# Sliding-window attention: units regrouped as two KV heads by two query heads, with the score scaling, mask and row maximum in one vector instruction

A Trainium2 kernel in raw Bass, reviewed for correctness before it was run.

## The reference

~~~python
import math
import jax, jax.numpy as jnp
from jax import lax
import numpy as np
D_MODEL = 1024
BATCH = 1
SEQ = 512
DEPTH = 2
HEAD_DIM = 64
N_Q_HEADS = 16
N_KV_HEADS = 4
Q_PER_KV = N_Q_HEADS // N_KV_HEADS
WINDOW = 128
BLOCK = 128
ROPE_THETA = 10000.0
ATTN_Q_W = N_Q_HEADS * HEAD_DIM
ATTN_KV_W = N_KV_HEADS * HEAD_DIM
CONV_DIM = D_MODEL
CONV_WIDTH = 31
IN_COLS = ATTN_Q_W + 2 * ATTN_KV_W + 2 * CONV_DIM + 2 * D_MODEL
N_KEYS = 128
N_EXPERTS = N_KEYS * N_KEYS
N_RET_HEADS = 8
D_KEY = 256
HALF_KEY = D_KEY // 2
TOPK_HALF = 16
TOPK = 16
PEER_CHUNK = 128
EPS = 1e-6
NEG_INF = -1e30
kernel_name = "hybrid_swa_conformer_peer_adaln"
def rms_norm(x, g):
    xf = x.astype(jnp.float32)
    y = xf * lax.rsqrt(jnp.mean(xf * xf, axis=-1, keepdims=True) + EPS)
    return (y * g.astype(jnp.float32)).astype(x.dtype)
def layer_norm(x, g, b):
    xf = x.astype(jnp.float32)
    mu = jnp.mean(xf, axis=-1, keepdims=True)
    var = jnp.mean(jnp.square(xf - mu), axis=-1, keepdims=True)
    y = (xf - mu) * lax.rsqrt(var + EPS)
    return (y * g.astype(jnp.float32) + b.astype(jnp.float32)).astype(x.dtype)
def rope_tables(positions):
    inv = ROPE_THETA ** (-jnp.arange(0, HEAD_DIM, 2, dtype=jnp.float32) / HEAD_DIM)
    ang = positions.astype(jnp.float32)[..., None] * inv
    return jnp.cos(ang)[:, :, None, :], jnp.sin(ang)[:, :, None, :]
def apply_rope(t, cos, sin):
    t1, t2 = jnp.split(t.astype(jnp.float32), 2, axis=-1)
    return jnp.concatenate([t1 * cos - t2 * sin, t2 * cos + t1 * sin], axis=-1).astype(t.dtype)
def sliding_window_attention(q, k, v, sinks):
    B, S = q.shape[0], q.shape[1]
    nb = S // BLOCK
    qb = q.reshape(B, nb, BLOCK, N_KV_HEADS, Q_PER_KV, HEAD_DIM)
    def band(t):
        tb = t.reshape(B, nb, BLOCK, N_KV_HEADS, HEAD_DIM)
        prev = jnp.concatenate([jnp.zeros_like(tb[:, :1]), tb[:, :-1]], axis=1)
        return jnp.concatenate([prev, tb], axis=2)
    kb, vb = band(k), band(v)
    s = jnp.einsum('bnqgrd,bnkgd->bngrqk', qb, kb).astype(jnp.float32) * (HEAD_DIM ** -0.5)
    qi = jnp.arange(BLOCK)[:, None]
    kj = jnp.arange(2 * BLOCK)[None, :]
    diff = qi + BLOCK - kj
    in_window = (diff >= 0) & (diff < WINDOW)
    key_abs = jnp.arange(nb)[:, None, None] * BLOCK + kj[None] - BLOCK
    mask = in_window[None] & (key_abs >= 0)
    s = jnp.where(mask[None, :, None, None], s, NEG_INF)
    sink = sinks.astype(jnp.float32).reshape(N_KV_HEADS, Q_PER_KV)[None, None, :, :, None, None]
    m = jnp.maximum(jnp.max(s, axis=-1, keepdims=True), sink)
    p = jnp.exp(s - m)
    p = p / (jnp.sum(p, axis=-1, keepdims=True) + jnp.exp(sink - m))
    o = jnp.einsum('bngrqk,bnkgd->bnqgrd', p.astype(vb.dtype), vb)
    return o.reshape(B, S, N_Q_HEADS * HEAD_DIM)
def causal_depthwise_conv(u, w, b):
    y = lax.conv_general_dilated(u, w[:, None, :].astype(u.dtype), window_strides=(1,),
                                 padding=[(CONV_WIDTH - 1, 0)],
                                 dimension_numbers=('NWC', 'WIO', 'NWC'),
                                 feature_group_count=u.shape[-1])
    return y + b.astype(u.dtype)
def hybrid_mixer(h, cos, sin, w_in, q_norm_g, k_norm_g, sinks, w_o_attn,
                 conv_w, conv_b, conv_ln_g, conv_ln_b, w_o_conv, w_out):
    B, S, _ = h.shape
    z = h @ w_in
    cuts = [ATTN_Q_W, ATTN_Q_W + ATTN_KV_W, ATTN_Q_W + 2 * ATTN_KV_W,
            ATTN_Q_W + 2 * ATTN_KV_W + 2 * CONV_DIM]
    q, k, v, glu, gates = jnp.split(z, cuts, axis=-1)
    q = apply_rope(rms_norm(q.reshape(B, S, N_Q_HEADS, HEAD_DIM), q_norm_g), cos, sin)
    k = apply_rope(rms_norm(k.reshape(B, S, N_KV_HEADS, HEAD_DIM), k_norm_g), cos, sin)
    v = v.reshape(B, S, N_KV_HEADS, HEAD_DIM)
    attn = sliding_window_attention(q, k, v, sinks) @ w_o_attn
    ga, gb = jnp.split(glu, 2, axis=-1)
    u = ga * jax.nn.sigmoid(gb)
    u = causal_depthwise_conv(u, conv_w, conv_b)
    u = jax.nn.silu(layer_norm(u, conv_ln_g, conv_ln_b))
    conv = u @ w_o_conv
    g_attn, g_conv = jnp.split(gates, 2, axis=-1)
    merged = jax.nn.sigmoid(g_attn) * attn + jax.nn.sigmoid(g_conv) * conv
    return merged @ w_out
def peer(h, w_query, sub_keys, u_tab, v_tab):
    B, S, D = h.shape
    T = B * S
    xt = h.reshape(T, D)
    q = (xt @ w_query).reshape(T, N_RET_HEADS, 2, HALF_KEY)
    s = jnp.einsum('thpd,hpnd->thpn', q, sub_keys).astype(jnp.float32)
    s_half, i_half = lax.top_k(s, TOPK_HALF)
    cand_s = (s_half[:, :, 0, :, None] + s_half[:, :, 1, None, :]).reshape(T, N_RET_HEADS, TOPK_HALF * TOPK_HALF)
    cand_i = (i_half[:, :, 0, :, None] * N_KEYS + i_half[:, :, 1, None, :]).reshape(T, N_RET_HEADS, TOPK_HALF * TOPK_HALF)
    top_s, pos = lax.top_k(cand_s, TOPK)
    ids = jnp.take_along_axis(cand_i, pos, axis=-1)
    gates = jax.nn.softmax(top_s, axis=-1)
    def chunk(args):
        xc, idc, gc = args
        a = jax.nn.gelu(jnp.einsum('chkd,cd->chk', u_tab[idc], xc).astype(jnp.float32), approximate=False)
        coef = (gc * a).astype(xc.dtype)
        return jnp.einsum('chk,chkd->cd', coef, v_tab[idc])
    nc = T // PEER_CHUNK
    y = lax.map(chunk, (xt.reshape(nc, PEER_CHUNK, D),
                        ids.reshape(nc, PEER_CHUNK, N_RET_HEADS, TOPK),
                        gates.reshape(nc, PEER_CHUNK, N_RET_HEADS, TOPK)))
    return y.reshape(B, S, D)
def setup_inputs(seed: int = 0) -> dict:
    key = jax.random.key(seed)
    ks = jax.random.split(key, 24)
    f32 = jnp.float32
    D = D_MODEL
    def nrm(k, shape, scale):
        return jax.random.normal(k, shape, f32) * scale
    x = jax.random.normal(ks[0], (BATCH, SEQ, D), f32)
    c = jax.random.normal(ks[1], (BATCH, D), f32)
    offset = jax.random.randint(ks[2], (BATCH, 1), 0, 1024, dtype=jnp.int32)
    positions = (jnp.arange(SEQ, dtype=jnp.int32)[None, :] + offset).astype(jnp.int32)
    return {
        "x": x,
        "c": c,
        "positions": positions,
        "ada_w": nrm(ks[3], (DEPTH, D, 6 * D), 0.5 * D ** -0.5),
        "ada_b": nrm(ks[4], (DEPTH, 6 * D), 0.01),
        "norm_mix_g": 1.0 + nrm(ks[5], (DEPTH, D), 0.05),
        "w_in": nrm(ks[6], (DEPTH, D, IN_COLS), D ** -0.5),
        "q_norm_g": 1.0 + nrm(ks[7], (DEPTH, HEAD_DIM), 0.05),
        "k_norm_g": 1.0 + nrm(ks[8], (DEPTH, HEAD_DIM), 0.05),
        "attn_sinks": nrm(ks[9], (DEPTH, N_Q_HEADS), 0.5),
        "w_o_attn": nrm(ks[10], (DEPTH, ATTN_Q_W, D), ATTN_Q_W ** -0.5),
        "conv_w": nrm(ks[11], (DEPTH, CONV_WIDTH, CONV_DIM), CONV_WIDTH ** -0.5),
        "conv_b": nrm(ks[12], (DEPTH, CONV_DIM), 0.01),
        "conv_ln_g": 1.0 + nrm(ks[13], (DEPTH, CONV_DIM), 0.05),
        "conv_ln_b": nrm(ks[14], (DEPTH, CONV_DIM), 0.01),
        "w_o_conv": nrm(ks[15], (DEPTH, CONV_DIM, D), CONV_DIM ** -0.5),
        "w_out": nrm(ks[16], (DEPTH, D, D), D ** -0.5),
        "norm_ffn_g": 1.0 + nrm(ks[17], (DEPTH, D), 0.05),
        "peer_w_query": nrm(ks[18], (DEPTH, D, N_RET_HEADS * D_KEY), D ** -0.5),
        "peer_sub_keys": nrm(ks[19], (DEPTH, N_RET_HEADS, 2, N_KEYS, HALF_KEY), HALF_KEY ** -0.5),
        "peer_u": nrm(ks[20], (DEPTH, N_EXPERTS, D), D ** -0.5),
        "peer_v": nrm(ks[21], (DEPTH, N_EXPERTS, D), 0.5),
    }
def reference(x, c, positions, ada_w, ada_b, norm_mix_g, w_in, q_norm_g, k_norm_g, attn_sinks,
              w_o_attn, conv_w, conv_b, conv_ln_g, conv_ln_b, w_o_conv, w_out, norm_ffn_g,
              peer_w_query, peer_sub_keys, peer_u, peer_v):
    cos, sin = rope_tables(positions)
    c_act = jax.nn.silu(c)
    for l in range(DEPTH):
        mod = c_act @ ada_w[l] + ada_b[l]
        sh1, sc1, g1, sh2, sc2, g2 = [m[:, None, :] for m in jnp.split(mod, 6, axis=-1)]
        h = rms_norm(x, norm_mix_g[l]) * (1.0 + sc1) + sh1
        x = x + g1 * hybrid_mixer(h, cos, sin, w_in[l], q_norm_g[l], k_norm_g[l], attn_sinks[l],
                                  w_o_attn[l], conv_w[l], conv_b[l], conv_ln_g[l], conv_ln_b[l],
                                  w_o_conv[l], w_out[l])
        h = rms_norm(x, norm_ffn_g[l]) * (1.0 + sc2) + sh2
        x = x + g2 * peer(h, peer_w_query[l], peer_sub_keys[l], peer_u[l], peer_v[l])
    return x
_drawn_inputs = setup_inputs
def setup_inputs(seed=0):
    import zlib
    import numpy as np
    out = dict(_drawn_inputs(seed))
    spreads = {}
    factors = {'ada_b': 3.225,
     'norm_mix_g': 3.809,
     'q_norm_g': 8.0,
     'k_norm_g': 8.0,
     'attn_sinks': 8.0,
     'conv_b': 8.0,
     'conv_ln_g': 3.986,
     'conv_ln_b': 8.0}
    for name, (base, spread) in spreads.items():
        noise = np.random.default_rng([zlib.crc32(name.encode()), seed]).standard_normal(out[name].shape)
        drawn = base * np.exp(spread * noise) if base else spread * noise
        out[name] = __import__('jax').numpy.asarray(drawn.astype(out[name].dtype))
    for name, factor in factors.items():
        out[name] = (out[name] * factor).astype(out[name].dtype)
    return out
~~~

## The kernel before

This version passed the check below.

Parts that the change does not touch are left out, as marked.

~~~python
from contextlib import ExitStack
import numpy as np
import concourse.bass as bass
from concourse import mybir
F32 = mybir.dt.float32
F32R = mybir.dt.float32r
F16 = mybir.dt.float16
U32 = mybir.dt.uint32
I32 = mybir.dt.int32
ALU = mybir.AluOpType
ACT = mybir.ActivationFunctionType
AX = mybir.AxisListType.X
P = 128
DEPTH, D, T = 2, 1024, 512
C = D // P
HEAD, NKV, R = 64, 4, 4
NB = T // P
TAPS = 31
PAD = TAPS - 1
NKEYS = 128
RH, TOPK = 8, 16
EPS = 1e-6
LOWEST = -3.0e38
EARLY = 2
FIRST_GATES = 4
ND = T - P
NBD = NB - 1
GROUP = 8
GROUPS = ND // GROUP
U_ROUTE = 40
C_FIRST, C_TILES = 43, 75
HALF = 64
HALF_GROUPS = HALF // GROUP
STORED = ND // HALF - 2
NS = STORED * HALF
PARTS = 8
PART = NKEYS // PARTS
EXP_TILES = (8, 16, 24, 33)
SLOTS = 4
GATHER_TILE = 20
ADA_ALL = 6 * C
ADA_1 = 2 * C
ADA_2 = 6 * C
LN_STEPS = 2 * C
PAIRS = ((0, 3, TOPK), (3, TOPK, 4))
CAND = sum((a1 - a0) * b for a0, a1, b in PAIRS)
ROW4 = PAIRS[1][0] * TOPK // 4 - PAIRS[1][0]
DOTS_FIRST, DOTS_BY_GROUP = 4, 114
GATE_UP = 32768.0
TOP_STEPS = RH * 45 + NB * 65 + 2
I_K, I_V, I_Q = 2 * EARLY, 2 * EARLY + 2, 2 * EARLY + 4
I_GLU = I_Q + C - 2 * EARLY
I_AG = 28
I_AO = I_AG + FIRST_GATES
I_AP = I_AO + FIRST_GATES
I_CG = 44
I_CP = I_CG + 2 * FIRST_GATES
I_OUT = 60
I_QRY = 68
I_U = 84
I_W = I_U + NKEYS
NT = I_W + NKEYS
NE = I_W
O_GN = 0
O_CW = O_GN + 2 * C
O_CB = O_CW + C * TAPS
O_LG = O_CB + C
O_LB = O_LG + C
O_QG = O_LB + C
O_KG = O_QG + 1
O_SK = O_KG + 1
O_AB = O_SK + NKV * R
O_UB = O_AB + 6 * C
O_VB = O_UB + 1
PL = O_VB + 1
UNITS = NB * NKV
EARLY_TAPS = (0, 0, 0, 0, 5, 4, 3, 2, 2, 2, 2, 3, 3, 3, 3, 3)
UNIT_TAPS = (7, 7, 7, 6) + (8,) * (UNITS - 4)
GATE_TAPS = 7
ADDED = {5: (1, 2, 3, 4), 6: (5,)}
MIDDLE_LOADS = {54: (0, 1), 56: (2, 3), 58: (4, 5, 6), 60: (7, 8, 9, 10), 62: (11, 12, 13, 14),
                64: (15, 16, 17, 18), 66: (19, 20, 21, 22), 67: (23,), 69: (24, 25, 26), 71: (27,),
                76: (28,), 78: (29,), 80: (30,), 82: (31,)}
MIDDLE_USES = {53: (0, 1, 2), 55: (3, 4, 5, 6), 57: (7, 8, 9, 10), 59: (11, 12, 13, 14),
               60: (15, 16), 61: (17, 18), 62: (19, 20), 63: (21, 22), 64: (23,),
               70: (24,), 72: (25,), 74: (26,), 76: (27,), 78: (28,), 80: (29,), 82: (30,), 84: (31,)}
def gate_tile(c):
    return 2 * c if c < EARLY else I_GLU + 2 * c
def unit(u):
    p, n, half = u // (2 * NB), u // 2 % NB, u % 2
    return n, 2 * p + half, p, half, half * HEAD
def own(n):
    return P if n == 0 else 0
def group_tile(g):
    return C_FIRST + g * C_TILES // GROUPS
K_ID, K_MEAN, K_BLK, K_PERM, K_IOTA, K_MASK, K_INV, K_EPS, K_EPSK, K_EPSQ = 0, 128, 256, 384, 512, 640, 896, 897, 898, 899
NCON = 900
MAGIC = 12582912.0
PI = float(np.float32(3.1415925))
TP1 = 6.28125
TP2 = float(np.float32(0.00193500518798828125))
TP3 = float(2 * np.pi - TP1 - TP2)
def constants():
    k = np.arange(P)
    con = np.zeros((P, NCON), np.float32)
    con[:, K_ID:K_ID + P] = np.eye(P)
    con[:, K_MEAN:K_MEAN + P] = 1.0 / D
    con[:, K_BLK:K_BLK + P] = (k[:, None] // HEAD == k[None] // HEAD)
    half = HEAD // 2
    for m in range(P):
        if m % HEAD < half:
            con[m + half, K_PERM + m] = -1.0
# ... lines 113 to 124 left out
def build_trunk(nc, stream, u_rows, ada, params_d, keys_d, con_d, x_d, c_d, pos_d, c_scr, g_scr, out_d):
    with ExitStack() as ctx:
# ... lines 127 to 129 left out
        def sem(name):
            return ctx.enter_context(nc.semaphore(name))
# ... lines 132 to 175 left out
        KB = 1024
# ... lines 177 to 242 left out
        ps = ctx.enter_context(nc.psum_tensor("ps", [P, 8, 512], F32))
# ... lines 244 to 359 left out
        def _(sp):
# ... lines 361 to 372 left out
            with sp.Fori(0, DEPTH) as l:
# ... lines 374 to 416 left out
                for j in (4, 5):
                    load_cg(j % 4, j, l * (NKEYS + 4) + j + 1)
                def w_loads(r, k0=0, k1=32, rows=True):
                    for k in range(k0, k1):
                        load(k % 4, l * NT + I_W + 32 * r + k + 4)
# ... lines 422 to 440 left out
        def _(pool):
            nc.gpsimd.memset(spare[:, 20:21], 0.0).then_inc(room, 1)
            nc.gpsimd.memset(spare[:, 15:20], 0.0).then_inc(lo_done, 4)
            pool.wait_ge(lo_done, 4)
            with pool.Fori(0, DEPTH) as l:
                def low(s, g):
                    high = pool.snap(g + 1)
                    pool.wait_ge(hi_done, high)
                    nc.gpsimd.tensor_tensor(w_lo[:, s], raw[:, s], w_hi[:, s].bitcast(F32),
                                            ALU.subtract).then_inc(lo_done, 1)
                pool.wait_ge(hhi_done, 2 * l * C + 1)
                nc.gpsimd.tensor_tensor(spare[:, 19:20], spare[:, 17:18], spare[:, 18:19], ALU.add)
# ... lines 453 to 470 left out
                for n in range(SLOTS, 2 * P):
                    pool.wait_ge(room, l * (2 * P - SLOTS) + n - SLOTS + 1)
                    pool.wait_ge(row_used, l * 2 * P + n + 1)
                    nc.gpsimd.tensor_tensor(spare[:, 16:17], spare[:, 17:18], spare[:, 18:19], ALU.add).then_inc(room, 1)
                    gather(n)
        @block.tensor
        def _(pe):
# ... lines 478 to 487 left out
            with pe.Fori(0, DEPTH) as l:
# ... lines 489 to 532 left out
                def feature_sum(k):
                    pe.wait_ge(qsq, l * 10 + k + 1)
                    if k < 2:
                        mm = nc.tensor.matmul(ps[:, 7 - 4 * k], con[:, K_BLK:K_BLK + P], sq[:, k % 2], start=True, stop=True)
                    else:
                        p, r = (k - 2) // R, (k - 2) % R
                        for n in range(NB):
                            col = 2 * NB * R * p + 2 * R * n + 2 * r
                            mm = nc.tensor.matmul(ps[:, 7 - 2 * p, col:col + 2], sq[:, k % 2, n * P:(n + 1) * P],
                                                  con[:, K_BLK:K_BLK + P:HEAD], start=True, stop=True)
                    mm.then_inc(qss, 1)
                def rotate(k):
                    if k < 2:
                        pe.wait_ge(qn, l * 2 + k + 1)
                    else:
                        pe.wait_ge(bank_read[k % 2], read_no(I_Q + k - 2))
                    if k >= 2:
                        pe.wait_ge(qa, l * 10 + k - 1)
                    nc.tensor.matmul(ps[:, 4 + 2 * (k % 2)], con[:, K_PERM:K_PERM + P], qg[:, k % 2],
                                     start=True, stop=True).then_inc(rot, 1)
                def scores(u):
                    n, g, p, half, lo64 = unit(u)
                    if u == 0:
                        pe.wait_ge(qrope, l * 10 + 2 + R)
                        pe.wait_ge(v_ev, l * 2 + 2)
                    if u == UNITS // 2:
                        pe.wait_ge(qrope, l * 10 + 10)
                    if u >= 1:
                        pe.wait_ge(s_msk, l * UNITS + u)
                    for r in range(R):
                        mm = nc.tensor.matmul(ps[:, 2 + r // 2, (r % 2) * 256 + own(n):(r % 2) * 256 + 256],
                                              qT[lo64:lo64 + HEAD, p * R + r, n * P:(n + 1) * P],
                                              kT[lo64:lo64 + HEAD, p, n * P + own(n):(n + 2) * P],
                                              start=True, stop=True)
                    mm.then_inc(s_mm, 1)
                def turned(u):
                    pe.wait_ge(a_nrm, l * UNITS + u + 1)
                    if u >= 1:
                        pe.wait_ge(p_ev, l * 2 * UNITS + 2 * u)
                    if u == 0:
                        pe.wait_ge(qa, l * 10 + 9)
                        pe.wait_ge(rq_done, l * 2 + 2)
                    alone = unit(u)[0] == 0
                    for kb in range(int(alone), 2):
                        for r in range(R):
                            mm = nc.tensor.transpose(ps[:, 4 + kb, r * P:(r + 1) * P],
                                                     scores_sb[u % 2][:, r, kb * P:(kb + 1) * P], ident)
                        mm.then_inc(p_tr, 1 + alone)
                def values(u):
                    n, g, p, half, lo64 = unit(u)
                    if u == 0:
                        pe.wait_ge(qa, l * 10 + 10)
                    if u >= 1:
                        pe.wait_ge(o_lod, l * UNITS + u)
                    for kb in range(int(n == 0), 2):
                        pe.wait_ge(p_ev, l * 2 * UNITS + 2 * u + kb + 1)
                        mm = nc.tensor.matmul(ps[lo64:lo64 + HEAD, 6], vn[:, n + kb, g * HEAD:(g + 1) * HEAD],
                                              pT[:, kb].rearrange("k r q -> k (r q)"),
                                              start=kb == int(n == 0), stop=kb == 1)
                    mm.then_inc(o_mm, 1)
                first_pair(0, h_hi, h_lo, (hhi_done, 2 * l * C), (h_ready, 2 * l * C))
                for i in range(2, I_Q + C):
                    proj(i, h_hi, h_lo)
                    if i in (I_K + 1, I_K + 2):
                        feature_sum(i - I_K - 1)
                    if i in (I_K + 3, I_K + 4):
                        rotate(i - I_K - 3)
                    if i == I_Q + 1:
                        pe.wait_ge(qrt, l * 2 + 2)
                        for p in range(2):
                            pe.wait_ge(bank_read[p], read_no(I_V + p))
                        for n in range(NB):
                            for p in range(2):
                                cols = slice(2 * P * (n % 2) + P * p, 2 * P * (n % 2) + P * (p + 1))
                                mm = nc.tensor.transpose(ps[:, 2 + n // 2, cols], vT[:, p, n * P:(n + 1) * P], ident)
                        mm.then_inc(v_tr, 1)
                    if i >= I_Q + 1:
                        feature_sum(i - I_Q + 1)
                        rotate(i - I_Q + 1)
                    if i == I_Q + C - 2:
# ... lines 613 to 627 left out
                def channel_sum(c):
                    pe.wait_ge(conv_step, l * C * TAPS + (c // 2 + 1) * 2 * TAPS)
                    nc.tensor.matmul(ps[:, 7], mean, yT[:, c], start=c == 0, stop=c == C - 1).then_inc(ln_mm, 1)
                pe.wait_ge(o_lod, l * UNITS + UNITS)
                for i in range(I_AO, I_AP):
# ... lines 633 to 641 left out
                for c in range(5):
                    if c < 4:
                        pe.wait_ge(ln_sq, l * C + c + 1)
                    else:
                        pe.wait_ge(ln_sum, 3 * l + 3)
                    nc.tensor.matmul(ps[:, 6], mean, x_squares[:, c], start=c == 0, stop=c == 4).then_inc(ln_mm, 1)
                proj(I_CG + 3, h_hi, h_lo)
                first_pair(I_CG + FIRST_GATES, n_hi, n_lo, (ln_hi, l * C), (ln_lo, l * C))
# ... lines 650 to 657 left out
                pe.wait_ge(sq_done, l * C + C)
                token_sums(7, x_squares[:, C - 1], False, True).then_inc(sq_used, 1)
                spread(6, 2 * l + 1)
                def half_scores(hp):
# ... lines 662 to 714 left out
                W_ORDER = tuple(range(2, C)) + (0, 1)
                def experts(s, j, g, first, last):
                    pe.wait_ge(cf_ready, j + 5)
                    pe.wait_ge(lo_done, g + 5)
                    for c in range(C) if last else W_ORDER:
# ... lines 720 to 724 left out
                        if last:
                            if c == C - 1:
                                mm.then_inc(tile_done, 1)
                            if c == 0:
                                pe.wait_ge(row_used, (l + 1) * 2 * P + 4)
                            nc.tensor.transpose(ps[:, c, 0:P], y_sp[:, c * P:(c + 1) * P], ident).then_inc(y_tr, 1)
                    if not last:
                        mm.then_inc(tile_done, 1)
# ... lines 733 to 751 left out
        def _(act):
            act.wait_ge(c_in, 16)
            nc.scalar.activation(cact[:], cact[:], ACT.Silu).then_inc(c_silu, 1)
            for k, dst in enumerate((sinT, cosT)):
                act.wait_ge(rope_sin, 2 * k + 1)
                nc.scalar.activation(dst[:], turn[:], ACT.Sin).then_inc(rope_sin, 1)
            act.wait_ge(rope_in, 32)
            nc.scalar.copy(ident_r[:], ident).then_inc(id_r, 1)
            def root_table():
                nc.scalar.activation(spare[:, 30:31], eps, ACT.Sqrt)
# ... lines 762 to 768 left out
            for i in range(2):
                act.wait_ge(loaded[i], 16)
                nc.scalar.copy(w_hi[:, i], raw[:, i]).then_inc(hi_done, 1)
            with act.Fori(0, DEPTH) as l:
                def read_no(i):
                    return l * (NE // 2) + i // 2 + 2
                def high(s, g):
                    nc.scalar.copy(w_hi[:, s], raw[:, s]).then_inc(hi_done, 1)
                def high_at(i):
                    act.wait_ge(loaded[i % 4], (l * (NT // 4) + i // 4 + 1) * 16)
# ... lines 779 to 785 left out
                def modulated(w):
                    act.wait_ge(lay, 3 * l + w + 2)
                    for c in range(C):
# ... lines 789 to 794 left out
                        act.wait_ge(hs_done, n + 1)
                        nc.scalar.copy(h_hi[:, c], hs[:, c % 2]).then_inc(hhi_done, 1)
                act.wait_ge(sqx_used, l + 1)
                token_root(0)
                modulated(0)
                def sigmoid(tile, dst, buffer_read):
                    act.wait_ge(bank_read[1], buffer_read)
                    act.wait_ge(tile_done, l * NT + tile + 5)
                    nc.scalar.activation(dst, ps[:, 0], ACT.Sigmoid).then_inc(bank_read[0], 1)
                def key_root(k):
                    act.wait_ge(qss, l * 10 + k + 1)
                    nc.scalar.activation(hs[:, k], ps[:, 7 - 4 * k], ACT.Sqrt, scale=1.0 / HEAD, bias=eps_k).then_inc(qrt, 1)
                def query_root(p):
                    act.wait_ge(qss, l * 10 + 2 + R * (p + 1))
                    cols = slice(2 * NB * R * p, 2 * NB * R * (p + 1))
                    nc.scalar.activation(rq[:, p], ps[:, 7 - 2 * p, cols], ACT.Sqrt, bias=eps_q).then_inc(rq_in, 1)
                def probs(u):
                    sc, sm = scores_sb[u % 2][:, :, own(unit(u)[0]):], st[:, u % 2]
                    act.wait_ge(a_den, 3 * (l * UNITS + u) + 1)
                    act.wait_ge(a_neg, l * UNITS + u + 1)
                    for r in range(R):
                        nc.scalar.activation(sc[:, r], sc[:, r], ACT.Exp, bias=sm[:, 1, r:r + 1],
                                             accum_out=sm[:, 2, r:r + 1])
                    nc.scalar.activation(sm[:, 4], sm[:, 3], ACT.Exp).then_inc(a_exp, 1)
                def normalise(u):
                    sc = scores_sb[u % 2][:, :, own(unit(u)[0]):]
                    act.wait_ge(a_den, 3 * (l * UNITS + u) + 3)
                    for r in range(R):
                        ins = nc.scalar.mul(sc[:, r], sc[:, r], st[:, u % 2, 5, r:r + 1])
                    ins.then_inc(a_nrm, 1)
                def attended_high(u):
                    n, g, p, half, lo64 = unit(u)
                    act.wait_ge(o_mm, l * UNITS + u + 1)
                    nc.scalar.copy(o_hi[lo64:lo64 + HEAD, p * R:(p + 1) * R, n * P:(n + 1) * P],
                                   ps[lo64:lo64 + HEAD, 6].rearrange("f (r q) -> f r q", r=R)).then_inc(o_hid, 1)
                for i in range(I_Q + C):
                    high_at(i + 2)
                    b = i % 2
                    if i < I_K:
                        if b == 0:
                            act.wait_ge(tile_done, l * NT + i + 5)
                            nc.scalar.activation(sg[:, i // 2], ps[:, 0], ACT.Sigmoid).then_inc(bank_read[0], 1)
                    elif I_V <= i < I_Q:
                        act.wait_ge(tile_done, l * NT + i + 5)
                        nc.scalar.copy(vT[:, i - I_V], ps[:, b]).then_inc(bank_read[b], 1)
                        key_root(i - I_V)
                    else:
                        k = i - I_K if i < I_V else i - I_Q + 2
                        act.wait_ge(tile_done, l * NT + i + 5)
                        if k >= 2:
                            act.wait_ge(qss, l * 10 + k - 1)
                        nc.scalar.activation(sq[:, k % 2], ps[:, b], ACT.Square).then_inc(qsq, 1)
                        if k >= 2:
                            act.wait_ge(qa, l * 10 + k - 1)
                        gain = lp[:, O_KG:O_KG + 1] if k < 2 else lp[:, O_QG:O_QG + 1]
                        nc.scalar.mul(qg[:, k % 2], ps[:, b], gain).then_inc(bank_read[b], 1)
# ... lines 851 to 861 left out
                for u in range(UNITS):
# ... lines 863 to 877 left out
                    if not alone:
                        act.wait_ge(p_tr, l * 2 * UNITS + 2 * u + 1)
                        nc.scalar.copy(pT[:, 0], ps[:, 4].rearrange("k (r q) -> k r q", r=R)).then_inc(p_ev, 1)
                    act.wait_ge(p_tr, l * 2 * UNITS + 2 * u + 2)
                    nc.scalar.copy(pT[:, 1], ps[:, 5].rearrange("k (r q) -> k r q", r=R)).then_inc(p_ev, 1 + alone)
                    high_at(I_Q + C + u + 2)
                    if u + 1 < UNITS:
# ... lines 885 to 906 left out
                def late_gate_read(m):
                    act.wait_ge(tile_done, l * NT + I_CG + m + 5)
                    nc.scalar.copy(cgate[:, m], ps[:, m % 2]).then_inc(bank_read[m % 2], 1)
                high_at(I_CG + 2)
                first_gate(0)
# ... lines 912 to 920 left out
                for c in range(C):
# ... lines 922 to 924 left out
                    nc.scalar.activation(hs[:, c % 2], hx[:, c % 2], ACT.Silu, scale=lp[:, O_LG + c:O_LG + c + 1],
                                         bias=lp[:, O_LB + c:O_LB + c + 1]).then_inc(ln_silu, 1)
                    act.wait_ge(ln_silu, l * C + c + 1)
                    nc.scalar.copy(n_hi[:, c], hs[:, c % 2]).then_inc(ln_hi, 1)
                    if c < 2:
                        late_gate_read(2 + c)
# ... lines 931 to 933 left out
                for m in range(C):
# ... lines 935 to 940 left out
                    act.wait_ge(mrg, l * C + m + 1)
                    nc.scalar.copy(o_hi[:, m], hx[:, m % 2]).then_inc(mrg_hi, 1)
                def updated_square(c):
                    act.wait_ge(bank_read[c % 2], read_no(I_OUT + c))
# ... lines 945 to 958 left out
                def half_scores_in(hp):
                    act.wait_ge(r_mm, l * 16 + hp + 1)
                    if hp >= 8:
                        act.wait_ge(s_read, l * 8 + hp // 2 - 3)
                    nc.scalar.copy(S_ring[:, hp % 8], ps[:, 2 + hp % 4].rearrange("t (b n) -> t b n", b=NB)).then_inc(r_ev, 1)
                for i in range(I_QRY, I_U):
                    high_at(i + 2)
                    act.wait_ge(tile_done, l * NT + i + 5)
                    nc.scalar.copy(qk[:, i % 4], ps[:, i % 2]).then_inc(bank_read[i % 2], 1)
                    if i > I_QRY:
                        half_scores_in(i - 1 - I_QRY)
# ... lines 970 to 993 left out
                while u < NKEYS:
                    u_tile(u)
                    while g < GROUPS and group_tile(g) == u:
                        hb = g // HALF_GROUPS
                        if g % HALF_GROUPS == 0:
                            act.wait_ge(c_st, (l * STORED + max(hb - 1, 0)) * 16 * PARTS + 64)
                        for q in range(2):
                            n, tok = 2 * g + q, (GROUP * g + 4 * q) % HALF
# ... lines 1002 to 1005 left out
                        if g == GROUPS:
                            nc.scalar.copy(st[:, 0, 4], st[:, 0, 3]).then_inc(cg_free, 4)
                    u += 1
                def coef_high(s, r):
                    act.wait_ge(tile_done, l * NT + I_W + 4 * r + s + 1)
                    act.wait_ge(cg_free, l * (NKEYS + 4) + 4 * r + s + 5)
                    nc.scalar.copy(cf_hi[s][:], coef[:, s % 2]).then_inc(cf_hid, 1)
                coef_high(0, 0)
                act.wait_ge(row_used, l * 2 * P + P + 4)
# ... lines 1015 to 1034 left out
        def _(dve):
            starts = [(bank_read[0], 1), (bank_read[1], 1), (g_st[0], 16), (g_st[1], 16), (tile_done, 4),
                      (c_mm, 4), (c_ev, 4), (cf_ready, 4), (c_st, 64), (row_used, 4), (ada_in[3], 32), (mod_step, 1), (mod_add, 1), (x_upd, C), (primed, 1)]
            for n, (counter, start) in enumerate(starts):
                nc.vector.memset(spare[:, n:n + 1], 0.0).then_inc(counter, start)
            dve.wait_ge(rope_in, 32)
            nc.vector.tensor_copy(numbers[:], iota.rearrange("k (n o) -> k n o", o=1).broadcast_to([P, P, 2])).then_inc(numbered, 1)
            steps = [0]
            def step(ins):
                steps[0] += 1
                ins.then_inc(rope_step, 1)
                dve.wait_ge(rope_step, steps[0])
            step(nc.vector.tensor_copy(ang[:], pos_i[:]))
            step(nc.vector.tensor_scalar(ang[:], ang[:], con[:, K_INV:K_INV + 1], None, ALU.mult))
            for k in range(2):
# ... lines 1050 to 1060 left out
                step(nc.vector.tensor_scalar(turn[:], turn[:], 0.5 * np.pi * k, None, ALU.add))
                nc.vector.tensor_scalar(turn[:], turn[:], PI, -PI, ALU.min, ALU.max).then_inc(rope_sin, 1)
            def modulate(row, total):
                nc.vector.tensor_tensor_reduce(out=row, in0=row, in1=cact[:], scale=1.0, scalar=0.0,
                                               op0=ALU.mult, op1=ALU.add, accum_out=total).then_inc(mod_step, 1)
            def parameters(layer):
                nc.vector.tensor_copy(lp[:], params[:, layer].rearrange("p o n -> p (o n)")).then_inc(lay, 1)
            def sum_squares():
                for n, c in enumerate((3, 5)):
# ... lines 1070 to 1077 left out
            def first_low(i):
                dve.wait_ge(hi_done, i + 1)
                nc.vector.tensor_tensor(w_lo[:, i], raw[:, i], w_hi[:, i].bitcast(F32), ALU.subtract).then_inc(lo_done, 1)
            dve.wait_ge(numbered, 1)
            dve.wait_ge(c_silu, 1)
# ... lines 1083 to 1104 left out
            with dve.Fori(0, DEPTH) as l:
                def w_low(i):
                    dve.wait_ge(hi_done, l * NT + i + 1)
                    nc.vector.tensor_tensor(w_lo[:, i % 4], raw[:, i % 4], w_hi[:, i % 4].bitcast(F32),
                                            ALU.subtract).then_inc(lo_done, 1)
                def inverse_roots(k):
                    dve.wait_ge(rt_done, k + 1)
# ... lines 1112 to 1116 left out
                def norm(w):
                    n = 2 * l + w
                    def h_low(c):
                        dve.wait_ge(hhi_done, n * C + c + 1)
                        nc.vector.tensor_tensor(h_lo[:, c], hs[:, c % 2], h_hi[:, c].bitcast(F32),
                                                ALU.subtract).then_inc(h_ready, 1)
                    inverse_roots(2 * l + w)
                    dve.wait_ge(rs_wide, 2 * l + w + 1)
# ... lines 1125 to 1152 left out
                def query_scale(p):
                    dve.wait_ge(rq_in, l * 2 + p + 1)
                    nc.vector.reciprocal(rq[:, p], rq[:, p]).then_inc(rq_done, 1)
                def middle_rows(tile):
                    for k in MIDDLE_USES.get(tile, ()):
# ... lines 1158 to 1162 left out
                    dve.wait_ge(bank_read[0], read_no(tile))
                    dve.wait_ge(tile_done, l * NT + tile + 1 + 5)
                    nc.vector.tensor_tensor(uT[:, c, PAD:PAD + T], ps[:, 1], sg[:, c % 2],
                                            ALU.mult).then_inc(bank_read[1], 1)
                tapped = [0]
                def taps(count):
                    for nth in range(tapped[0], min(tapped[0] + count, C * TAPS)):
                        c, k = 2 * (nth // (2 * TAPS)) + nth % 2, nth // 2 % TAPS
                        weight = lp[:, O_CW + TAPS * c + k:O_CW + TAPS * c + k + 1]
                        if k == 0:
                            dve.wait_ge(pad0, l + 1)
                            dve.wait_ge(bank_read[1], read_no(gate_tile(c) + 1))
                            ins = nc.vector.tensor_scalar(yT[:, c], uT[:, c, 0:T], weight, lp[:, O_CB + c:O_CB + c + 1],
                                                          ALU.mult, ALU.add)
                        else:
                            dve.wait_ge(conv_step, l * C * TAPS + nth - 1)
                            ins = nc.vector.scalar_tensor_tensor(out=yT[:, c], in0=uT[:, c, k:k + T], scalar=weight,
                                                                 in1=yT[:, c], op0=ALU.mult, op1=ALU.add)
                        ins.then_inc(conv_step, 1)
                    tapped[0] = min(tapped[0] + count, C * TAPS)
                def masked(u):
                    n, g, p, half, lo64 = unit(u)
                    sc, sm = scores_sb[u % 2][:, :, own(n):], st[:, u % 2]
                    mask = con[:, K_MASK + own(n):K_MASK + 256]
                    sink = lp[:, O_SK + g * R:O_SK + (g + 1) * R]
                    k = l * UNITS + u + 1
                    dve.wait_ge(rq_done, l * 2 + p + 1)
                    dve.wait_ge(s_mm, k)
                    if u == 1:
                        dve.wait_ge(qss, l * 10 + 10)
                    if u >= 2:
                        dve.wait_ge(p_tr, l * 2 * UNITS + 2 * u - 2)
                    for r in range(R):
                        col = 2 * R * n + 2 * r + half
                        ins = nc.vector.scalar_tensor_tensor(
                            out=sc[:, r], in0=ps[:, 2 + r // 2, (r % 2) * 256 + own(n):(r % 2) * 256 + 256],
                            scalar=rq[:, p, col:col + 1], in1=mask, op0=ALU.mult, op1=ALU.add)
                    ins.then_inc(s_msk, 1)
                    dve.wait_ge(s_msk, k)
                    nc.vector.tensor_reduce(sm[:, 0], sc, AX, ALU.max).then_inc(a_max, 1)
                    dve.wait_ge(a_max, 2 * (l * UNITS + u) + 1)
                    nc.vector.tensor_tensor(sm[:, 5], sm[:, 0], sink, ALU.max).then_inc(a_max, 1)
                    dve.wait_ge(a_max, 2 * (l * UNITS + u) + 2)
                    nc.vector.tensor_tensor(sm[:, 3], sink, sm[:, 5], ALU.subtract).then_inc(a_den, 1)
                    nc.vector.tensor_scalar(sm[:, 1], sm[:, 5], -1.0, None, ALU.mult).then_inc(a_neg, 1)
                def shares(u):
                    sm = st[:, u % 2]
                    dve.wait_ge(a_exp, l * UNITS + u + 1)
                    nc.vector.tensor_tensor(sm[:, 0], sm[:, 2], sm[:, 4], ALU.add).then_inc(a_den, 1)
                    dve.wait_ge(a_den, 3 * (l * UNITS + u) + 2)
                    nc.vector.reciprocal(sm[:, 5], sm[:, 0]).then_inc(a_den, 1)
                def attended_low(u):
                    n, g, p, half, lo64 = unit(u)
                    dve.wait_ge(o_hid, l * UNITS + u + 1)
                    dst = (slice(lo64, lo64 + HEAD), slice(p * R, (p + 1) * R), slice(n * P, (n + 1) * P))
                    nc.vector.tensor_tensor(o_lo[dst], ps[lo64:lo64 + HEAD, 6].rearrange("f (r q) -> f r q", r=R),
                                            o_hi[dst].bitcast(F32), ALU.subtract).then_inc(o_lod, 1)
                for i in range(I_Q + C):
                    w_low(i + 2)
                    if i < I_K and i % 2 == 1:
                        gated(i // 2)
                    if I_V <= i < I_Q:
                        key_scale(i - I_V)
                    if I_Q <= i < I_Q + 2:
                        roped(i - I_Q)
                    if i >= I_Q + 2:
                        roped(i - I_Q)
                    if i == I_Q + C - 1:
                        query_scale(0)
                        masked(0)
                    taps(EARLY_TAPS[i])
                roped(8)
                shares(0)
                query_scale(1)
                masked(1)
                roped(9)
                for u in range(UNITS):
# ... lines 1240 to 1254 left out
                def attn_gated(m, tile, gate):
                    dve.wait_ge(tile_done, l * NT + tile + 5)
                    nc.vector.tensor_tensor(qT[:, m], ps[:, tile % 2], gate, ALU.mult).then_inc(bank_read[tile % 2], 1)
                for i in range(I_AO, I_CG):
                    taps(GATE_TAPS)
# ... lines 1260 to 1271 left out
                for c in range(C):
                    nc.vector.tensor_tensor(yT[:, c], yT[:, c], ps[:, 7], ALU.subtract).then_inc(ln_step, 1)
                    if c == 2:
                        w_low(I_CG + 3)
# ... lines 1276 to 1286 left out
                def conv_low(c):
                    dve.wait_ge(ln_hi, l * C + c + 1)
                    nc.vector.tensor_tensor(n_lo[:, c], hs[:, c % 2], n_hi[:, c].bitcast(F32),
                                            ALU.subtract).then_inc(ln_lo, 1)
                for c in range(C):
                    if c >= 2:
# ... lines 1293 to 1297 left out
                for m in range(C):
# ... lines 1299 to 1316 left out
                    dve.wait_ge(bank_read[b], read_no(i))
                    nc.vector.tensor_tensor(hx[:, m % 2], hx[:, m % 2], qT[:, m], ALU.add).then_inc(mrg, 1)
                    middle_rows(i) if m < C - 1 else None
                    dve.wait_ge(mrg_hi, l * C + m + 1)
                    nc.vector.tensor_tensor(o_lo[:, m], hx[:, m % 2], o_hi[:, m].bitcast(F32),
                                            ALU.subtract).then_inc(mrg_lo, 1)
                middle_rows(I_OUT - 1)
                dve.wait_ge(mod_step, l * ADA_ALL + ADA_1 + C + 1)
# ... lines 1325 to 1353 left out
                dots = [0]
                def mark(ins):
                    count[0] += 1
                    ins.then_inc(top_step, 1)
                def settle():
                    dve.wait_ge(top_step, l * TOP_STEPS + count[0])
                def guard():
                    mark(nc.vector.memset(spare[:, 0:1], 0.0))
                def dot():
# ... lines 1363 to 1366 left out
                    nc.vector.tensor_tensor_reduce(out=row, in0=row, in1=h_tok[:, :, 0:P], scale=1.0, scalar=0.0,
                                                   op0=ALU.mult, op1=ALU.add,
                                                   accum_out=a_sp[:, n:n + 1]).then_inc(row_used, 1)
                def top16(segments, last_read=None):
                    def found(r8):
# ... lines 1372 to 1386 left out
                for b in range(RH):
# ... lines 1388 to 1391 left out
                    settle()
                    nc.vector.memset(spare[:, 21 + b:22 + b], 0.0).then_inc(s_read, 1)
                    middle_rows(I_QRY + 2 * b + 2)
                dve.wait_ge(mod_step, l * ADA_ALL + ADA_ALL + 1)
                nc.vector.tensor_tensor(md[:, 5 * C:6 * C], md[:, 5 * C:6 * C], lp[:, O_AB + 5 * C:O_AB + 6 * C],
                                        ALU.add).then_inc(mod_sum, 1)
                for tt in range(NB):
# ... lines 1399 to 1419 left out
                    nc.vector.tensor_tensor(t16[:], t16[:], esum[:, 0].rearrange("t (h o) -> t h o", o=1)
                                            .broadcast_to([P, RH, TOPK]), ALU.subtract).then_inc(g_exp, 1)
                    mark(nc.vector.tensor_copy(parts[:, 0:2], shifted[:, 0:2]))
                    settle()
# ... lines 1424 to 1465 left out
                    if tt >= 1:
                        ins.then_inc(rt_ready, 1)
                assert count[0] == TOP_STEPS, count[0]
                def u_low(u):
                    dve.wait_ge(hi_done, l * NT + I_U + u + 1)
                    nc.vector.tensor_tensor(w_lo[:, u % 4], raw[:, u % 4], w_hi[:, u % 4].bitcast(F32),
                                            ALU.subtract).then_inc(lo_done, 1)
                dve.wait_ge(lo_done, l * NT + I_U + U_ROUTE + 4)
                u_low(U_ROUTE)
# ... lines 1475 to 1483 left out
                for tt in range(1, NB):
# ... lines 1485 to 1489 left out
                    nc.vector.scalar_tensor_tensor(out=gate_lo[:, cols], in0=gate, scalar=GATE_UP, in1=gate_hi[:, cols],
                                                   op0=ALU.mult, op1=ALU.subtract).then_inc(rt_ev, 1)
                dve.wait_ge(rt_ev, (l + 1) * NBD)
                cube = [P, GROUP // 2, NKEYS, 2]
# ... lines 1494 to 1528 left out
                def mixed_low(k, r):
                    dve.wait_ge(cf_hid, l * NKEYS + 4 * r + k + 1)
                    nc.vector.tensor_tensor(cf_lo[k % 4][:], coef[:, k % 2], cf_hi[k % 4][:].bitcast(F32),
                                            ALU.subtract).then_inc(cf_ready, 1)
                def weight_low(k, r):
                    dve.wait_ge(hi_done, l * NT + I_W + 4 * r + k + 1)
# ... lines 1535 to 1586 left out
_OUT = [((1, T, D), "float32")]
def lay_tiles(w):
    return w.reshape(C, P, -1, P).transpose(2, 1, 0, 3)
def kernel(**inputs):
# ... lines 1591 to 1613 left out
    params = np.concatenate([
# ... lines 1615 to 1617 left out
        np.tile(a["q_norm_g"], (1, 2)).T[:, :, None], np.tile(a["k_norm_g"], (1, 2)).T[:, :, None],
# ... lines 1619 to 1634 left out
    aps = [nc.dram_tensor(k, v.shape, mybir.dt.from_np(v.dtype), kind="ExternalInput").ap() for k, v in arrays.items()]
    c_scr = nc.dram_tensor("c_scratch", (STORED, P, NKEYS, HALF), F32).ap()
    g_scr = nc.dram_tensor("gelu_scratch", (NKEYS, P, ND), F32).ap()
    out = nc.dram_tensor("trunk_out", (P, C, T), F32, kind="ExternalOutput").ap()
# ... lines 1639 to 1643 left out
~~~

## The change

Each attention unit used to cover one KV head with four query heads, using half the rows or columns of the PE array. A unit now covers both KV heads of a pair with two query heads each, so neighbouring score matmuls use different row halves of the array and neighbouring value matmuls different column halves. The attended output then fills all 128 partitions with half the columns, which shortens its evacuation. On the vector engine, `tensor_tensor_reduce` adds the mask, applies the inverse query norm and yields the row maximum, replacing a separate reduction and one semaphore step.

~~~diff
--- before.py
+++ after.py
@@ -86,10 +86,10 @@
                70: (24,), 72: (25,), 74: (26,), 76: (27,), 78: (28,), 80: (29,), 82: (30,), 84: (31,)}
 def gate_tile(c):
     return 2 * c if c < EARLY else I_GLU + 2 * c
 def unit(u):
-    p, n, half = u // (2 * NB), u // 2 % NB, u % 2
-    return n, 2 * p + half, p, half, half * HEAD
+    p, n, pair = u // (2 * NB), u // 2 % NB, u % 2
+    return n, p, pair
 def own(n):
     return P if n == 0 else 0
 def group_tile(g):
     return C_FIRST + g * C_TILES // GROUPS
@@ -550,21 +550,23 @@
                         pe.wait_ge(qa, l * 10 + k - 1)
                     nc.tensor.matmul(ps[:, 4 + 2 * (k % 2)], con[:, K_PERM:K_PERM + P], qg[:, k % 2],
                                      start=True, stop=True).then_inc(rot, 1)
                 def scores(u):
-                    n, g, p, half, lo64 = unit(u)
+                    n, p, pair = unit(u)
                     if u == 0:
                         pe.wait_ge(qrope, l * 10 + 2 + R)
                         pe.wait_ge(v_ev, l * 2 + 2)
                     if u == UNITS // 2:
                         pe.wait_ge(qrope, l * 10 + 10)
                     if u >= 1:
                         pe.wait_ge(s_msk, l * UNITS + u)
-                    for r in range(R):
-                        mm = nc.tensor.matmul(ps[:, 2 + r // 2, (r % 2) * 256 + own(n):(r % 2) * 256 + 256],
-                                              qT[lo64:lo64 + HEAD, p * R + r, n * P:(n + 1) * P],
-                                              kT[lo64:lo64 + HEAD, p, n * P + own(n):(n + 2) * P],
-                                              start=True, stop=True)
+                    for q in range(2):
+                        for half in range(2):
+                            rows64 = slice(half * HEAD, (half + 1) * HEAD)
+                            mm = nc.tensor.matmul(ps[:, 2 + half, q * 256 + own(n):q * 256 + 256],
+                                                  qT[rows64, p * R + 2 * pair + q, n * P:(n + 1) * P],
+                                                  kT[rows64, p, n * P + own(n):(n + 2) * P],
+                                                  start=True, stop=True)
                     mm.then_inc(s_mm, 1)
                 def turned(u):
                     pe.wait_ge(a_nrm, l * UNITS + u + 1)
                     if u >= 1:
@@ -578,18 +580,20 @@
                             mm = nc.tensor.transpose(ps[:, 4 + kb, r * P:(r + 1) * P],
                                                      scores_sb[u % 2][:, r, kb * P:(kb + 1) * P], ident)
                         mm.then_inc(p_tr, 1 + alone)
                 def values(u):
-                    n, g, p, half, lo64 = unit(u)
+                    n, p, pair = unit(u)
                     if u == 0:
                         pe.wait_ge(qa, l * 10 + 10)
                     if u >= 1:
                         pe.wait_ge(o_lod, l * UNITS + u)
                     for kb in range(int(n == 0), 2):
                         pe.wait_ge(p_ev, l * 2 * UNITS + 2 * u + kb + 1)
-                        mm = nc.tensor.matmul(ps[lo64:lo64 + HEAD, 6], vn[:, n + kb, g * HEAD:(g + 1) * HEAD],
-                                              pT[:, kb].rearrange("k r q -> k (r q)"),
-                                              start=kb == int(n == 0), stop=kb == 1)
+                        for half in range(2):
+                            head = (2 * p + half) * HEAD
+                            mm = nc.tensor.matmul(ps[half * HEAD:(half + 1) * HEAD, 6, 0:2 * P], vn[:, n + kb, head:head + HEAD],
+                                                  pT[:, kb, 2 * half:2 * half + 2].rearrange("k r q -> k (r q)"),
+                                                  start=kb == int(n == 0), stop=kb == 1)
                     mm.then_inc(o_mm, 1)
                 first_pair(0, h_hi, h_lo, (hhi_done, 2 * l * C), (h_ready, 2 * l * C))
                 for i in range(2, I_Q + C):
                     proj(i, h_hi, h_lo)
@@ -822,12 +826,13 @@
                     for r in range(R):
                         ins = nc.scalar.mul(sc[:, r], sc[:, r], st[:, u % 2, 5, r:r + 1])
                     ins.then_inc(a_nrm, 1)
                 def attended_high(u):
-                    n, g, p, half, lo64 = unit(u)
+                    n, p, pair = unit(u)
+                    c = p * R + 2 * pair
                     act.wait_ge(o_mm, l * UNITS + u + 1)
-                    nc.scalar.copy(o_hi[lo64:lo64 + HEAD, p * R:(p + 1) * R, n * P:(n + 1) * P],
-                                   ps[lo64:lo64 + HEAD, 6].rearrange("f (r q) -> f r q", r=R)).then_inc(o_hid, 1)
+                    nc.scalar.copy(o_hi[:, c:c + 2, n * P:(n + 1) * P],
+                                   ps[:, 6, 0:2 * P].rearrange("f (r q) -> f r q", r=2)).then_inc(o_hid, 1)
                 for i in range(I_Q + C):
                     high_at(i + 2)
                     b = i % 2
                     if i < I_K:
@@ -1180,43 +1185,46 @@
                                                                  in1=yT[:, c], op0=ALU.mult, op1=ALU.add)
                         ins.then_inc(conv_step, 1)
                     tapped[0] = min(tapped[0] + count, C * TAPS)
                 def masked(u):
-                    n, g, p, half, lo64 = unit(u)
+                    n, p, pair = unit(u)
                     sc, sm = scores_sb[u % 2][:, :, own(n):], st[:, u % 2]
                     mask = con[:, K_MASK + own(n):K_MASK + 256]
-                    sink = lp[:, O_SK + g * R:O_SK + (g + 1) * R]
+                    two = lambda x: x.rearrange("q (h r) -> q h r", h=2)
+                    sink = two(lp[:, O_SK + 2 * p * R:O_SK + 2 * (p + 1) * R])[:, :, 2 * pair:2 * pair + 2]
                     k = l * UNITS + u + 1
                     dve.wait_ge(rq_done, l * 2 + p + 1)
                     dve.wait_ge(s_mm, k)
                     if u == 1:
                         dve.wait_ge(qss, l * 10 + 10)
                     if u >= 2:
                         dve.wait_ge(p_tr, l * 2 * UNITS + 2 * u - 2)
-                    for r in range(R):
-                        col = 2 * R * n + 2 * r + half
-                        ins = nc.vector.scalar_tensor_tensor(
-                            out=sc[:, r], in0=ps[:, 2 + r // 2, (r % 2) * 256 + own(n):(r % 2) * 256 + 256],
-                            scalar=rq[:, p, col:col + 1], in1=mask, op0=ALU.mult, op1=ALU.add)
+                    nc.vector.memset(spare[:, 0:1], 0.0)
+                    for s in range(R):
+                        half, q = s // 2, s % 2
+                        col = 2 * R * n + 2 * (2 * pair + q) + half
+                        ins = nc.vector.tensor_tensor_reduce(
+                            out=sc[:, s], in0=ps[:, 2 + half, q * 256 + own(n):q * 256 + 256], in1=mask,
+                            scale=rq[:, p, col:col + 1], scalar=LOWEST, op0=ALU.add, op1=ALU.max,
+                            accum_out=sm[:, 0, s:s + 1])
                     ins.then_inc(s_msk, 1)
                     dve.wait_ge(s_msk, k)
-                    nc.vector.tensor_reduce(sm[:, 0], sc, AX, ALU.max).then_inc(a_max, 1)
-                    dve.wait_ge(a_max, 2 * (l * UNITS + u) + 1)
-                    nc.vector.tensor_tensor(sm[:, 5], sm[:, 0], sink, ALU.max).then_inc(a_max, 1)
-                    dve.wait_ge(a_max, 2 * (l * UNITS + u) + 2)
-                    nc.vector.tensor_tensor(sm[:, 3], sink, sm[:, 5], ALU.subtract).then_inc(a_den, 1)
+                    nc.vector.tensor_tensor(two(sm[:, 5]), two(sm[:, 0]), sink, ALU.max).then_inc(a_max, 1)
+                    dve.wait_ge(a_max, l * UNITS + u + 1)
+                    nc.vector.tensor_tensor(two(sm[:, 3]), sink, two(sm[:, 5]), ALU.subtract).then_inc(a_den, 1)
                     nc.vector.tensor_scalar(sm[:, 1], sm[:, 5], -1.0, None, ALU.mult).then_inc(a_neg, 1)
                 def shares(u):
                     sm = st[:, u % 2]
                     dve.wait_ge(a_exp, l * UNITS + u + 1)
                     nc.vector.tensor_tensor(sm[:, 0], sm[:, 2], sm[:, 4], ALU.add).then_inc(a_den, 1)
                     dve.wait_ge(a_den, 3 * (l * UNITS + u) + 2)
                     nc.vector.reciprocal(sm[:, 5], sm[:, 0]).then_inc(a_den, 1)
                 def attended_low(u):
-                    n, g, p, half, lo64 = unit(u)
+                    n, p, pair = unit(u)
+                    c = p * R + 2 * pair
                     dve.wait_ge(o_hid, l * UNITS + u + 1)
-                    dst = (slice(lo64, lo64 + HEAD), slice(p * R, (p + 1) * R), slice(n * P, (n + 1) * P))
-                    nc.vector.tensor_tensor(o_lo[dst], ps[lo64:lo64 + HEAD, 6].rearrange("f (r q) -> f r q", r=R),
+                    dst = (slice(0, P), slice(c, c + 2), slice(n * P, (n + 1) * P))
+                    nc.vector.tensor_tensor(o_lo[dst], ps[:, 6, 0:2 * P].rearrange("f (r q) -> f r q", r=2),
                                             o_hi[dst].bitcast(F32), ALU.subtract).then_inc(o_lod, 1)
                 for i in range(I_Q + C):
                     w_low(i + 2)
                     if i < I_K and i % 2 == 1:
~~~

## The check

The check is the build for the chip, then a run in the instruction-level simulator with its race detector on. The run must end, and the outputs must be finite and agree with the reference within bounds. The ways it can end:

A. it passes
B. a data race: two accesses to the same memory (SBUF, PSUM or DRAM) that nothing orders, a PSUM bank conflict among them
C. a semaphore race: a wait that different increments can meet, or an increment or clear that is not ordered with a wait and can change what the wait sees
D. deadlock or hang: instructions wait on each other for ever, whether the build finds the cycle, the simulator stops, or the run times out
E. NaN or inf turns up in an output or on the way
F. wrong values: finite, but they differ from the reference by more than the check allows
G. a read of memory that was never written or still holds another tile's data, or an access out of bounds
H. the build refuses the kernel: no space, an operand or instruction that the hardware rules do not allow, or a check of the builder such as low-precision accumulation
I. the chip stops the program with an error

## The review, before the run

**New vector instruction (least trust).** `tensor_tensor_reduce` now takes a `[P, 1]` access pattern as `scale`, with `op0=ALU.add`, `op1=ALU.max` and `scalar=LOWEST`. The visible older uses (`modulate` and `dot`) have `scale=1.0`, mult and add, so they settle neither the pointer form nor the place where the scale applies.
- Inside the window the mask should be 0, so `(s + 0) * rq` and `s * rq + 0` agree.
- Outside it, the mask may be multiplied by `rq`, about 1/sqrt(sum of q²). With `norm_mix_g` near 3.8 that sum is several hundred or more, so `rq` is a few hundredths.
- A mask near -1e30 stays below -1e28, and even one near -3e38 cannot overflow. Only a small mask constant would fail, and its line is not shown.
- Operands: one PSUM tensor, one SBUF tensor and an fp32 pointer scalar, which the engine allows.

**Interleaved accumulation groups in bank 6.** `values` opens half 0 and half 1 with start before either closes. Outputs are `ps[0:64, 6]` and `ps[64:128, 6]`, so quadrants 0–1 and 2–3. The Trainium skill's PSUM page says a start clears written-bits only over the bank and the quadrants written, so the groups are independent. A model clearing the whole bank would lose half 0's first partial sum for n ≥ 1. For n = 0 only kb = 1 runs, with start and stop both true.

**Row tiles and banks.** `scores` writes `ps[:, 2 + half, q * 256 ...]`. Rows 0–63 only reach bank 2 and rows 64–127 only bank 3, so concurrent row tiles never share a bank. Every score group is a single matmul.

**Index mapping, slot s = 2·half + q.**
- Query column `p * R + 2 * pair + q` is the old `p*R + r` with r = 2·pair + q.
- `col = 2*R*n + 2*(2*pair+q) + half` matches the old formula.
- Sink: eight columns from `O_SK + 2*p*R`, viewed as (2, 4) and cut to (2, 2), gives head (2p+half)·4 + 2·pair + q.
- `pT[:, kb, 2*half:2*half+2]` and `vn[..., head:head+HEAD]` use the same half.
- `o_hi[:, c:c+2]` with c = p·4 + 2·pair restores the old layout, so the output projection is unaffected.
- `probs`, `turned` and `normalise` work per slot and use only `unit(u)[0]`, still n.

**Semaphores.** `a_max` drops from two increments per unit to one, and its wait becomes `l * UNITS + u + 1`. `a_den` keeps three per unit, `a_neg`, `s_msk`, `s_mm`, `o_mm`, `o_hid` and `o_lod` one each, and `p_tr` and `p_ev` two. At u = 8, `p` becomes 1, where the `qrope` wait already stands.

**Reuse in flight.**
- Banks 2 and 3: the next `scores` waits `s_msk`, raised by the last reduction.
- Bank 6: the next `values` waits `o_lod`. `attended_low` itself waits `o_hid`, so the scalar and vector reads are ordered.
- `scores_sb[u % 2]` and `sm[:, 0]`: the wait `p_tr >= 2u-2` means `turned(u-2)` ended, after `normalise(u-2)` and the reciprocal of `shares(u-2)`.
- The maxima are read after `dve.wait_ge(s_msk, k)`; the last increment covers the earlier instructions of the in-order engine, as before.
- The added `memset(spare[:, 0:1])` hits a cell already used by `guard`. The `s_msk` increment and wait after it separate it from the next one.

**Uninitialised reads.** Bank 6 is read at columns 0:256 on all partitions, and both halves write exactly those. For n = 0, scores, mask and transposes all start at column 128.

**Numerics.** Scores, sums and sinks stay fp32, and the maximum still includes the sink.

The remaining doubt is the reduction's interface and the mask size; nothing visible contradicts either.

A 0.73, B 0.04, C 0.02, D 0.01, E 0.02, F 0.08, G 0.02, H 0.07, I 0.01

Forecast: A.

## The result

The version passed the check. It also gave the right result on a Trainium2 chip.

## Which parts matter

Each of these was run through the same check:

- the change without its part at lines 554 to 566 (from `n, g, p, half, lo64 = unit(u)`) of the kernel before: was refused by the build ("ValueError: not enough values to unpack (expected 5, got 3) /   line 1645, in kernel: build_trunk(nc, *aps, c_scr, g_scr, out) /   line 476, in build_trunk: @block.tensor")

## Why

The regrouping holds because producers, consumers and counts were all converted to the same slot order, s = 2·half + q.

**Scores.** The bank follows `half` in `ps[:, 2 + half, q * 256 + own(n):q * 256 + 256]`, and `half` also picks the operand rows in `rows64`. Rows 0–63 write only bank 2 and rows 64–127 only bank 3, so score matmuls on different row tiles never share a bank. Swapping the roles of `half` and `q` in that output would send both row tiles into one bank, which the hardware does not arbitrate (not run). Each group is one matmul with `start=True, stop=True`, so no partial sum is at risk.

**Values.** Two groups are open at once in bank 6 when n ≥ 1. The order is kb=0 half 0 (start), kb=0 half 1 (start), then the two kb=1 matmuls. The outputs are `ps[half * HEAD:(half + 1) * HEAD, 6, 0:2 * P]`, so the groups lie in quadrants 0–1 and 2–3. The second start does not touch the first group's written-bits. Had both halves been placed on the same partitions with different columns, the second start would have cleared the first group's bits. Its kb=1 matmul would then have overwritten the kb=0 sum (not run).

**One increment for several matmuls.** `s_mm` and `o_mm` ride on the last matmul only. The Trainium skill's TensorE page states that matmuls complete in program order, so that one increment covers both halves.

**Row maximum.** `tensor_tensor_reduce` writes the masked score and, through `accum_out=sm[:, 0, s:s + 1]`, its maximum. The last of the four raises `s_msk`, and `dve.wait_ge(s_msk, k)` stands before the maxima are read. In the reference every query has its own key in the window, so the seed `LOWEST` and the masked entries cannot win, given a large negative mask.

**Reuse of `sm[:, 0]`.** `shares(u-2)` puts a sum into the same cells. `masked(u)` waits for `p_tr` at `2 * u - 2`, which means `turned` has finished for units up to u−2. `turned(u-2)` waited on `a_nrm`, and `normalise(u-2)` waited on the third `a_den` step, the reciprocal that reads the sum.

**Counts.** `a_max` now gets one increment per unit, and its wait is `l * UNITS + u + 1`. With the first of the two old waits, `2 * (l * UNITS + u) + 1`, unit 0 of trip 0 would need 1 and pass. Unit 1 would need 3, while the vector engine had raised only 1 in unit 0 and 1 in unit 1. The waiter is the only engine seen to raise it, so it would wait for ever (not run).

**Layout.** `c = p * R + 2 * pair` puts the two heads of both halves where the old code put them in `o_hi` and `o_lo`. `sink` and `col` use the same half and pair, and `pT` and `vn` the same half. A sink slice left at four consecutive columns would pair heads with the wrong sinks and give finite wrong values (not run).

**The run with a part left out.** With lines 554 to 566 kept as before, the build stopped with "not enough values to unpack (expected 5, got 3)". That shows only that `unit` and a caller that unpacks its result must change together. It says nothing about banks or ordering.

**Not settled.** The pass shows that the builder accepts a `[P, 1]` access pattern as `scale`. It does not show whether the scale applies before or after the mask is added. With a mask of 0 or a very large negative number the two orders give the same probabilities, and the line that sets the mask is left out. The purpose of the added `memset(spare[:, 0:1], 0.0)` is not settled either.

## On a chip

The check counts a PSUM bank conflict among its data races, but a simulator pass alone is no proof that concurrent row tiles do not collide in PSUM, or that open groups do not lose written-bits, on silicon; the Trainium skill's PSUM page describes both hazards, and the code avoids them by bank and by quadrant. Here the version also gave the right result on a Trainium2 chip. The timing gain is not shown by anything printed.

## The review in hindsight

The forecast was right. Two steps decided it. One was working out that bank 6 holds two open groups in quadrants 0–1 and 2–3, and that a start clears only the quadrants it writes. The other was following the slot mapping through `sink`, `col`, `pT`, `vn` and `o_hi` instead of trusting the renaming. The count of `a_max` against its shortened wait ruled out a hang at that wait.

The place named as least certain, the pointer `scale` of `tensor_tensor_reduce`, was a fair reserve, since the older visible calls use only `scale=1.0`. The argument that either order of scale and mask serves was enough to go on without knowing the exact rule, and the runs still do not settle that rule.

One small gap: the review did not say why `LOWEST` is a safe seed, namely that each query's own key is always in its window.

## What to carry to other kernels

When matmuls are regrouped to use both halves of the PE array, check two things with numbers: matmuls on different row tiles that can run at the same time must not write one bank and 32-partition quadrant, and accumulation groups open together in one bank, each begun with its own start, must lie in different 32-partition quadrants. When an instruction that raised a semaphore is folded into another, recount increments per unit against every wait formula, for the first unit and for the second. When a helper's return value changes shape, every caller that unpacks it must change with it, and every caller that indexes it must be checked; here one unconverted caller was enough for the build to stop.
